# A change to a kernel

A Trainium2 kernel in raw Bass for eight cores. Each change is traced through the code before it is run; then its result is given, and at the end why.

## The inputs

From the reference program:

~~~python
D_MODEL = 1024
BATCH = 16
SEQ = 2048
DEPTH = 1
CONV_WIDTH = D_MODEL
CONV_KERNEL = 31
GLA_HEADS = 4
GLA_KEY_DIM = D_MODEL // 2
GLA_VAL_DIM = D_MODEL
GLA_DK = GLA_KEY_DIM // GLA_HEADS
GLA_DV = GLA_VAL_DIM // GLA_HEADS
GATE_RANK = 16
GATE_TEMP = 16.0
CHUNK = 64
EPS = 1e-6
IN_SIZES = (CONV_WIDTH, CONV_WIDTH, CONV_WIDTH,
            GLA_KEY_DIM, GLA_KEY_DIM, GLA_VAL_DIM, GATE_RANK, GLA_VAL_DIM,
            D_MODEL, D_MODEL)
IN_SPLITS = tuple(int(s) for s in np.cumsum(IN_SIZES)[:-1])
IN_WIDTH = int(sum(IN_SIZES))
kernel_name = "hybrid_conformer_conv_gla_gated_merge"
def setup_inputs(seed: int = 0) -> dict:
    key = jax.random.key(seed)
    ks = jax.random.split(key, 16)
    f32 = jnp.float32
    nrm = lambda k, shape, scale: jax.random.normal(k, shape, f32) * scale
    L = DEPTH
    return {
        "x": jax.random.normal(ks[0], (BATCH, SEQ, D_MODEL), f32),
        "norm_g": 1.0 + nrm(ks[1], (L, D_MODEL), 0.02),
        "w_in": nrm(ks[2], (L, D_MODEL, IN_WIDTH), D_MODEL ** -0.5),
        "conv_w": nrm(ks[3], (L, CONV_KERNEL, CONV_WIDTH), CONV_KERNEL ** -0.5),
        "conv_b": nrm(ks[4], (L, CONV_WIDTH), 0.02),
        "conv_ln_g": 1.0 + nrm(ks[5], (L, CONV_WIDTH), 0.02),
        "conv_ln_b": nrm(ks[6], (L, CONV_WIDTH), 0.02),
        "w_conv_out": nrm(ks[7], (L, CONV_WIDTH, D_MODEL), CONV_WIDTH ** -0.5),
        "gate_w2": nrm(ks[8], (L, GATE_RANK, GLA_KEY_DIM), GATE_RANK ** -0.5),
        "gate_b": nrm(ks[9], (L, GLA_KEY_DIM), 0.1),
        "gla_norm_g": 1.0 + nrm(ks[10], (L, GLA_DV), 0.02),
        "w_gla_out": nrm(ks[11], (L, GLA_VAL_DIM, D_MODEL), GLA_VAL_DIM ** -0.5),
        "w_out": nrm(ks[12], (L, D_MODEL, D_MODEL), D_MODEL ** -0.5),
        "final_g": 1.0 + nrm(ks[13], (D_MODEL,), 0.02),
    }
~~~

## The kernel

This version passes the check below. Parts that the changes do not touch are left out, as marked.

~~~python
import numpy as np
from contextlib import ExitStack
import concourse.bass as bass
import concourse.mybir as mybir
from concourse.bass_utils import run_bass_kernel_spmd
F32 = mybir.dt.float32
BF16 = mybir.dt.bfloat16
AF = mybir.ActivationFunctionType
ALU = mybir.AluOpType
ENGS = ("pe", "act", "dve", "pool", "sp")
D = 1024
SEQ = 2048
NCORE = 8
TOK_CORE = 4096
T = 512
NT = TOK_CORE // T
TPS = SEQ // T
EPS = 1e-6
NR = 18
KTAPS = 31
U_CG = lambda c: 2 * c
U_CV = lambda c: 2 * c + 1
U_V = lambda half: 16 + 4 * half
U_CONV = lambda c: 24 + c
U_Q = lambda h: 32 + h
U_K = lambda h: 36 + h
U_GR = lambda half: 40 + 4 * half
U_CZ = lambda c: 48 + c
U_MC = lambda c: 56 + c
U_WCO = lambda c: 64 if c == 0 else 63 + 3 * c
U_MG = lambda c: 65 if c == 0 else 64 + 3 * c
U_WGO = lambda c: 68 + 3 * c if c < 7 else 87
U_WO = lambda half: 88 + 4 * half
N_U = 96
class Buf:
    __slots__ = ("name", "w", "r")
    def __init__(self, name):
        self.name = name
        self.w = None
        self.r = {}
class Op:
    __slots__ = ("eng", "fn", "waits", "marked", "clock", "idx", "dma_sem", "dma_val")
class Sched:
    def __init__(self):
        self.prog = {e: [] for e in ENGS}
        self.clock = {e: {} for e in ENGS}
        self.dma_cnt = {}
        self._dma_clock = {}
        self.n_waits = 0
    def op(self, eng, fn, reads=(), writes=(), dma_sem=None):
        is_dma = dma_sem is not None
        deps = {}
        def add(tok, raw):
            if tok is None:
                return
            if tok[0] == "e" and tok[1] == eng and not is_dma and not raw and eng == "pe":
                return
            k = (tok[0], tok[1])
            if deps.get(k, -1) < tok[2]:
                deps[k] = tok[2]
        for b in reads:
            add(b.w, True)
        for b in writes:
            add(b.w, False)
            for kk, vv in b.r.items():
                add((kk[0], kk[1], vv), False)
        clk = self.clock[eng]
        o = Op()
        o.eng = eng
        o.fn = fn
        o.waits = []
        o.marked = False
        o.dma_sem = dma_sem
        o.idx = len(self.prog[eng])
        for k, v in deps.items():
            if clk.get(k, -1) >= v:
                continue
            o.waits.append((k, v))
            self.n_waits += 1
            if k[0] == "e":
                src = self.prog[k[1]][v]
                src.marked = True
                src_clock = src.clock
            else:
                src_clock = self._dma_clock[(k[1], v)]
            for kk, vv in src_clock.items():
                if clk.get(kk, -1) < vv:
                    clk[kk] = vv
            if clk.get(k, -1) < v:
                clk[k] = v
        if is_dma:
            val = self.dma_cnt.get(dma_sem, 0) + 16
            self.dma_cnt[dma_sem] = val
            o.dma_val = val
            tok = ("d", dma_sem, val)
            self._dma_clock[(dma_sem, val)] = dict(clk)
        else:
            tok = ("e", eng, o.idx)
        o.clock = dict(clk)
        self.prog[eng].append(o)
        for b in reads:
            b.r[(tok[0], tok[1])] = tok[2]
        for b in writes:
            b.w = tok
            b.r = {}
        return tok
    def finalize_counts(self):
        self.cnts = {}
        for e in ENGS:
            c = 0
            lst = []
            for o in self.prog[e]:
                if o.marked:
                    c += 1
                lst.append(c)
            self.cnts[e] = lst
# ... lines 117 to 130 left out
def build_nc(n_tiles=NT):
    nc = bass.Bass("TRN2", target_bir_lowering=False)
    x_d = nc.dram_tensor("x", [TOK_CORE, D], F32, kind="ExternalInput").ap()
    w_f = nc.dram_tensor("w", [N_U, 128, 1024], F32, kind="ExternalInput").ap()
    pp_d = nc.dram_tensor("pp", [128, 40], F32, kind="ExternalInput").ap()
    gw2_d = nc.dram_tensor("gw2", [128, 512], F32, kind="ExternalInput").ap()
    ng_d = nc.dram_tensor("ng", [D], F32, kind="ExternalInput").ap()
    fg_d = nc.dram_tensor("fg", [D], F32, kind="ExternalInput").ap()
    cst_d = nc.dram_tensor("cst", [128, 512], F32, kind="ExternalInput").ap()
    out_d = nc.dram_tensor("out", [TOK_CORE, D], F32, kind="ExternalOutput").ap()
    w_b = nc.dram_tensor("w_b", [N_U, 128, 1024], BF16, kind="Internal").ap()
    usc_t = nc.dram_tensor("usc", [4, 128, 544], BF16, kind="Internal")
    usc = usc_t.ap()
    S = Sched()
    dma_sem_names = []
    def newsem(name):
        dma_sem_names.append(name)
        return name
    with ExitStack() as es:
        def sb(name, shape, dt):
            return es.enter_context(nc.sbuf_tensor("sb_" + name, shape, dt))
        def ps(name, shape, dt):
            return es.enter_context(nc.psum_tensor("ps_" + name, shape, dt))
# ... lines 154 to 156 left out
        maskb = sb("maskb", [128, 128], BF16)
        onesb = sb("onesb", [128, 128], BF16)
        scanm = sb("scanm", [128, 512], BF16)
        Gn = sb("Gn", [128, D], F32)
        Gf = sb("Gf", [128, D], F32)
        pp = sb("pp", [128, 40], F32)
# ... lines 163 to 176 left out
        halo = sb("halo", [128, 8, 32], BF16)
        U1 = sb("U1", [128, 8, T], F32)
        sgr = sb("sgr", [128, 4, D], BF16)
        vT = sb("vT", [128, 4, D], BF16)
        yb = sb("yb", [128, 8, T], BF16)
        qs = sb("qs", [128, 4, T], BF16)
        ks = sb("ks", [128, 4, T], BF16)
        Tst = sb("Tst", [128, 4, 256], F32)
        Rbf = sb("Rbf", [128, 2, 4, 256], BF16)
        ssx = sb("ssx", [128, 16], F32)
        sso = sb("sso", [128, 4, 4], F32)
        tail = sb("tail", [128, 4], F32)
        gar = sb("gar", [128, 4, 4], F32)
        FP = sb("FP", [128, 10, 512], F32)
        HP = sb("HP", [128, 4, 512], BF16)
        junk = sb("junk", [128, 256], BF16)
        pb = [ps("pb%d" % i, [128, 512], F32) for i in range(6)]
        pb6 = ps("pb6", [128, 1024], BF16)
        pb7 = ps("pb7", [128, 512], F32)
        pb = pb + [pb6, pb7]
        eng_sems = {e: es.enter_context(nc.semaphore("s_" + e)) for e in ENGS}
        B = {}
        def mk(name, n=None):
            if n is None:
                B[name] = Buf(name)
            else:
                B[name] = [Buf("%s%d" % (name, i)) for i in range(n)]
        for nm in ["cst", "identb", "maskb", "onesb", "scanm", "Gn", "Gf", "pp", "gw2", "glr", "wglr",
                   "tail", "gar", "junk"]:
            mk(nm)
        mk("halo", 8); mk("ssx", 16); mk("sso", 4); mk("Tst", 4)
        mk("wn", NR); mk("xa", 2); mk("hb", 2); mk("hT", 2); mk("u", 4)
        mk("U1", 8); mk("aconv", 8); mk("sgr", 4); mk("vT", 4); mk("agla", 4); mk("yb", 8)
        mk("qs", 4); mk("ks", 4); mk("on", 2); mk("kts", 2); mk("atm", 2)
        mk("FP", 10); mk("HP", 4); mk("pb", 8)
        mk("w_b", N_U)
        mk("outdone", 4)
        B["Rbf"] = [[Buf("Rbf%d_%d" % (i, h)) for h in range(4)] for i in range(2)]
        B["u4"] = [[Buf("u4_%d_%d" % (i, g)) for g in range(4)] for i in range(8)]
        mk("usc", 4)
        PB = B["pb"]
        U4ALL = [b for l in B["u4"] for b in l]
        OVER = B["aconv"] + B["agla"] + B["on"] + B["kts"] + B["atm"]
        def handoff(srcs, dsts):
            for d in dsts:
                for s_ in srcs:
                    toks = dict(s_.r)
                    if s_.w is not None:
                        toks[(s_.w[0], s_.w[1])] = max(toks.get((s_.w[0], s_.w[1]), -1), s_.w[2])
                    for kk, vv in toks.items():
                        if d.r.get(kk, -1) < vv:
                            d.r[kk] = vv
# ... lines 229 to 232 left out
        S.op("sp", lambda e: e.dma_start(out=Gf[:], in_=fg_d.partition_broadcast(128)), writes=[B["Gf"]],
             dma_sem=newsem("c_gf"))
        S.op("pool", lambda e: e.dma_start(out=gw2[:], in_=gw2_d), writes=[B["gw2"]], dma_sem=newsem("c_gw"))
        cast_pos = [0]
        def issue_casts(upto, step=4):
            upto = min(upto, N_U)
            while cast_pos[0] < upto:
                a = cast_pos[0]
                b_ = min(a + step, upto)
                S.op("pool", lambda e, a=a, b_=b_: e.dma_start(out=w_b[a:b_], in_=w_f[a:b_]),
                     writes=B["w_b"][a:b_], dma_sem=newsem("cn%d" % a))
                cast_pos[0] = b_
# ... lines 245 to 247 left out
        S.op("dve", lambda e: e.tensor_scalar(out=pp[:, 32:36], in0=pp[:, 32:36], scalar1=-1.0, scalar2=0.0,
                                              op0=ALU.mult, op1=ALU.add), reads=[B["pp"]], writes=[B["pp"]])
        S.op("dve", lambda e: e.memset(scanm[:], 1.0), writes=[B["scanm"]])
        S.op("dve", lambda e: e.memset(scanm[:].rearrange("p (c t) -> p c t", c=4)[:, :, 0:1], 0.0),
             reads=[B["scanm"]], writes=[B["scanm"]])
        S.op("dve", lambda e: e.memset(u[:], 0.0), writes=B["u"])
        S.op("dve", lambda e: e.memset(onesb[:], 1.0), writes=[B["onesb"]])
        nar_sems = [newsem("wn%d" % i) for i in range(NR)]
        loaded = [0]
        n_total = n_tiles * N_U
        def ensure(g):
            lim = min(g, n_total)
            while loaded[0] < lim:
                m = loaded[0]
                slot = m % NR
                uid = m % N_U
                assert B["w_b"][uid].w is not None, ("cast not issued", uid)
                S.op("sp", lambda e, slot=slot, uid=uid: e.dma_start(out=wn[:, slot, :], in_=w_b[uid]),
                     reads=[B["w_b"][uid]], writes=[B["wn"][slot]], dma_sem=nar_sems[slot])
                loaded[0] += 1
        last = [-1]
        def units(t, uid, n):
            g = t * N_U + uid
            assert g == last[0] + 1, (uid, last[0] - t * N_U)
            last[0] = g + n - 1
            ensure(g + NR)
            return [(wn[:, (g + i) % NR, :], B["wn"][(g + i) % NR]) for i in range(n)]
        def unit(t, uid):
            return units(t, uid, 1)[0]
        pj = {"set": [0, 1], "i": 0}
        def set_pbanks(banks):
            pj["set"] = list(banks)
            pj["i"] = 0
        def next_pbank():
            pj["i"] = (pj["i"] + 1) % len(pj["set"])
            return pj["set"][pj["i"]]
        def proj_fm(t, uid, hbuf):
            wap, wbuf = unit(t, uid)
            bi = next_pbank()
            for kc in range(8):
                S.op("pe", lambda e, bi=bi, kc=kc, wap=wap: e.matmul(
                    pb[bi][:], lhsT=wap[:, kc * 128:(kc + 1) * 128], rhs=hT[:, hbuf, kc, :],
                    start=(kc == 0), stop=(kc == 7)),
                    reads=[wbuf, B["hT"][hbuf]], writes=[PB[bi]])
            return bi
        def proj_from(t, uid, src, srcbufs, perk=False):
            wap, wbuf = unit(t, uid)
            bi = next_pbank()
            for kc in range(8):
                S.op("pe", lambda e, bi=bi, kc=kc, wap=wap: e.matmul(
                    pb[bi][:], lhsT=wap[:, kc * 128:(kc + 1) * 128], rhs=src[:, kc, :],
                    start=(kc == 0), stop=(kc == 7)),
                    reads=[wbuf] + ([srcbufs[kc]] if perk else list(srcbufs)), writes=[PB[bi]])
            return bi
        xa_sems = [newsem("xa0"), newsem("xa1")]
        def pre_load(t, s):
            p = s % 2
            r0 = t * T + s * 128
            S.op("sp", lambda e, p=p, r0=r0: e.dma_start(out=xa[:, p, :], in_=x_d[r0:r0 + 128, :]),
                 writes=[B["xa"][p]], dma_sem=xa_sems[p])
        def pre_elem(t, s):
            p = s % 2
            col = (t * 4 + s) % 8
            S.op("act", lambda e, p=p, col=col: e.activation(
                out=hb[:, p, :], in_=xa[:, p, :], func=AF.Square, accum_out=ssx[:, col:col + 1]),
                reads=[B["xa"][p]], writes=[B["hb"][p], B["ssx"][col]])
            S.op("pool", lambda e, col=col: e.tensor_scalar(
                out=ssx[:, col:col + 1], in0=ssx[:, col:col + 1], scalar1=1.0 / D, scalar2=EPS,
                op0=ALU.mult, op1=ALU.add), reads=[B["ssx"][col]], writes=[B["ssx"][col]])
            S.op("pool", lambda e, col=col: e.tensor_tensor(
                out=ssx[:, col:col + 1], in0=ssx[:, col:col + 1], in1=pp[:, 26:27], op=ALU.pow),
                reads=[B["ssx"][col], B["pp"]], writes=[B["ssx"][col]])
            S.op("dve", lambda e, p=p, col=col: e.scalar_tensor_tensor(
                out=hb[:, p, :], in0=xa[:, p, :], scalar=ssx[:, col:col + 1], in1=Gn[:],
                op0=ALU.mult, op1=ALU.mult),
                reads=[B["xa"][p], B["ssx"][col], B["Gn"]], writes=[B["hb"][p]])
        def pre_pe(t, s):
            p = s % 2
            hbuf = t % 2
            for c in range(8):
                S.op("pe", lambda e, p=p, c=c: e.transpose(
                    out=pb6[:, c * 128:(c + 1) * 128], in_=hb[:, p, c * 128:(c + 1) * 128], identity=identb[:]),
                    reads=[B["hb"][p], B["identb"]], writes=[PB[6]])
            S.op("act", lambda e, hbuf=hbuf, s=s: e.activation(
                out=hT[:, hbuf, :, s * 128:(s + 1) * 128],
                in_=pb6[:].rearrange("p (c t) -> p c t", c=8), func=AF.Copy),
                reads=[PB[6]], writes=[B["hT"][hbuf]])
        xr_sems = [newsem("xr%d" % i) for i in range(4)]
        out_sems = [newsem("o%d" % i) for i in range(4)]
        u4_sems = [[newsem("u4s_%d_%d" % (i, g)) for g in range(4)] for i in range(8)]
        usc_sems = [newsem("usc%d" % i) for i in range(4)]
        MU, RS = 8, 9
        def glu(t, c):
            hbuf = t % 2
            ub = c % 4
            th = 8 + c % 2
            bg = proj_fm(t, U_CG(c), hbuf)
            S.op("act", lambda e, bg=bg, th=th: e.activation(out=FP[:, th, :], in_=pb[bg][:], func=AF.Tanh, scale=0.5),
                 reads=[PB[bg]], writes=[B["FP"][th]])
            bv = proj_fm(t, U_CV(c), hbuf)
            S.op("pool", lambda e, ub=ub, c=c: e.tensor_copy(out=u[:, ub, 0:30], in_=halo[:, c, 0:30]),
                 reads=[B["halo"][c]], writes=[B["u"][ub]])
            S.op("dve", lambda e, bv=bv, th=th, ub=ub: e.scalar_tensor_tensor(
                out=u[:, ub, 30:542], in0=FP[:, th, :], scalar=1.0, in1=pb[bv][:], op0=ALU.add, op1=ALU.mult),
                reads=[PB[bv], B["FP"][th]], writes=[B["u"][ub]])
            S.op("pool", lambda e, ub=ub, c=c: e.tensor_copy(out=halo[:, c, 0:30], in_=u[:, ub, 512:542]),
                 reads=[B["u"][ub]], writes=[B["halo"][c]])
            S.op("sp", lambda e, ub=ub: e.dma_start(out=usc[ub], in_=u[:, ub, :]),
                 reads=[B["u"][ub]], writes=[B["usc"][ub]], dma_sem=usc_sems[ub])
        def shift(c):
            ub = c % 4
            for g in range(4):
                src = bass.AP(usc_t, ub * 128 * 544 + g, [[544, 32], [32 * 544, 4], [1, 540]])
                S.op("sp", lambda e, c=c, g=g, src=src: e.dma_start(
                    out=u4[32 * g:32 * g + 32, c, :, 0:540], in_=src),
                    reads=[B["usc"][ub]], writes=[B["u4"][c][g]], dma_sem=u4_sems[c][g])
        def conv_mm(t, c):
            wap, wbuf = unit(t, U_CONV(c))
            cbk = c % 4
            for j in range(8):
                for b in range(4):
                    S.op("pe", lambda e, cbk=cbk, j=j, b=b, c=c, wap=wap: e.matmul(
                        pb[cbk][32 * b:32 * b + 32, :], lhsT=wap[:, b * 256 + j * 32:b * 256 + j * 32 + 32],
                        rhs=u4[:, c, b, 4 * j:4 * j + 512],
                        start=(j == 0), stop=(j == 7), tile_position=(0, 32 * b)),
                        reads=[wbuf] + B["u4"][c], writes=[PB[cbk]])
            S.op("act", lambda e, cbk=cbk, c=c: e.activation(
                out=U1[:, c, :], in_=pb[cbk][:], func=AF.Identity, scale=0.5, bias=pp[:, c:c + 1]),
                reads=[PB[cbk], B["pp"]], writes=[B["U1"][c]])
            vsq = 2 + c % 2
            S.op("act", lambda e, cbk=cbk, c=c, vsq=vsq: e.activation(
                out=HP[:, vsq, :], in_=pb[cbk][:], func=AF.Square, scale=0.5, bias=pp[:, c:c + 1]),
                reads=[PB[cbk], B["pp"]], writes=[B["HP"][vsq]])
            vbi = c % 2
            S.op("dve", lambda e, c=c, vbi=vbi: e.tensor_copy(out=HP[:, vbi, :], in_=U1[:, c, :]),
                 reads=[B["U1"][c]], writes=[B["HP"][vbi]])
        def conv_stat(c):
            for q, hp in ((4, c % 2), (5, 2 + c % 2)):
                for b in range(4):
                    S.op("pe", lambda e, hp=hp, c=c, b=b, q=q: e.matmul(
                        pb[q][32 * b:32 * b + 32, :], lhsT=onesb[:, 32 * b:32 * b + 32], rhs=HP[:, hp, :],
                        start=(c == 0), stop=(c == 7), tile_position=(0, 32 * b)),
                        reads=[B["onesb"], B["HP"][hp]], writes=[PB[q]])
        def conv_rstd():
            S.op("dve", lambda e: e.tensor_scalar(out=FP[:, MU, :], in0=pb[4][:], scalar1=1.0 / D, scalar2=0.0,
                                                  op0=ALU.mult, op1=ALU.add),
                 reads=[PB[4]], writes=[B["FP"][MU]])
            S.op("dve", lambda e: e.tensor_tensor(out=FP[:, RS, :], in0=FP[:, MU, :], in1=FP[:, MU, :], op=ALU.mult),
                 reads=[B["FP"][MU]], writes=[B["FP"][RS]])
            S.op("dve", lambda e: e.scalar_tensor_tensor(out=FP[:, RS, :], in0=pb[5][:], scalar=1.0 / D,
                                                         in1=FP[:, RS, :], op0=ALU.mult, op1=ALU.subtract),
                 reads=[PB[5], B["FP"][RS]], writes=[B["FP"][RS]])
            S.op("act", lambda e: e.activation(out=FP[:, RS, :], in_=FP[:, RS, :], func=AF.Ln, bias=pp[:, 30:31]),
                 reads=[B["FP"][RS], B["pp"]], writes=[B["FP"][RS]])
            S.op("act", lambda e: e.activation(out=FP[:, RS, :], in_=FP[:, RS, :], func=AF.Exp, scale=-0.5),
                 reads=[B["FP"][RS]], writes=[B["FP"][RS]])
        def ln(c):
            S.op("pool", lambda e, c=c: e.tensor_tensor(out=U1[:, c, :], in0=U1[:, c, :], in1=FP[:, MU, :],
                                                        op=ALU.subtract),
                 reads=[B["U1"][c], B["FP"][MU]], writes=[B["U1"][c]])
            S.op("dve", lambda e, c=c: e.tensor_tensor(out=U1[:, c, :], in0=U1[:, c, :], in1=FP[:, RS, :],
                                                       op=ALU.mult),
                 reads=[B["U1"][c], B["FP"][RS]], writes=[B["U1"][c]])
            S.op("act", lambda e, c=c: e.activation(out=U1[:, c, :], in_=U1[:, c, :], func=AF.Silu,
                                                    scale=pp[:, 8 + c:9 + c], bias=pp[:, 16 + c:17 + c]),
                 reads=[B["U1"][c], B["pp"]], writes=[B["U1"][c]])
        def cz(t, c):
            bz = proj_fm(t, U_CZ(c), t % 2)
            S.op("act", lambda e, bz=bz, c=c: e.activation(out=aconv[:, c, :], in_=pb[bz][:], func=AF.Silu),
                 reads=[PB[bz]], writes=[B["aconv"][c]])
            S.op("dve", lambda e, c=c: e.tensor_tensor(out=aconv[:, c, :], in0=U1[:, c, :], in1=aconv[:, c, :],
                                                       op=ALU.mult),
                 reads=[B["U1"][c], B["aconv"][c]], writes=[B["aconv"][c]])
        def mc(t, c):
            bm = proj_fm(t, U_MC(c), t % 2)
            S.op("act", lambda e, bm=bm, c=c: e.activation(out=yb[:, c, :], in_=pb[bm][:], func=AF.Tanh, scale=0.5),
                 reads=[PB[bm]], writes=[B["yb"][c]])
        def gate_in(t):
            hbuf = t % 2
            bi = next_pbank()
            S.op("pe", lambda e: e.drain())
            for kc in range(8):
                q = kc % 4
                S.op("pe", lambda e, bi=bi, kc=kc, q=q: e.matmul(
                    pb[bi][32 * q:32 * q + 32, :], lhsT=wglr[:, kc * 32:kc * 32 + 32], rhs=hT[:, hbuf, kc, :],
                    start=(kc < 4), stop=(kc >= 4), tile_position=(0, 32 * q)),
                    reads=[B["wglr"], B["hT"][hbuf]], writes=[PB[bi]])
            S.op("pe", lambda e: e.drain())
            S.op("act", lambda e, bi=bi: e.activation(out=glr[:], in_=pb[bi][:], func=AF.Copy),
                 reads=[PB[bi]], writes=[B["glr"]])
        def gate_z(t):
            for h in range(4):
                bi = next_pbank()
                S.op("pe", lambda e, bi=bi, h=h: e.matmul(pb[bi][:], lhsT=gw2[:, h * 128:(h + 1) * 128], rhs=glr[:],
                                                          start=True, stop=True),
                     reads=[B["glr"], B["gw2"]], writes=[PB[bi]])
                S.op("act", lambda e, bi=bi, h=h: e.activation(out=FP[:, 4 + h, :], in_=pb[bi][:], func=AF.Exp,
                                                               scale=-1.0, bias=pp[:, 32 + h:33 + h]),
                     reads=[PB[bi], B["pp"]], writes=[B["FP"][4 + h]])
            f4 = FP[:, 4:8, :].rearrange("p a t -> p (a t)")
            S.op("act", lambda e: e.activation(out=f4, in_=f4, func=AF.Ln, bias=1.0),
                 reads=B["FP"][4:8], writes=B["FP"][4:8])
# ... lines 450 to 454 left out
        def decay_scan(h):
            S.op("dve", lambda e: e.tensor_tensor_scan(
                out=FP[:, 4 + h, :], data0=scanm[:], data1=FP[:, 4 + h, :], initial=0.0, op0=ALU.mult, op1=ALU.add),
                reads=[F4[h], B["scanm"]], writes=[F4[h]])
        def decay_sub(h):
            a = slice(4 * h, 4 * h + 4)
            S.op("dve", lambda e: e.tensor_tensor(out=x3[:, a, :], in0=f3[:, a, :],
                                                  in1=f3[:, a, 63:64].to_broadcast([128, 4, 128]),
                                                  op=ALU.subtract), reads=[F4[h]], writes=[X4[h]])
        def decay_exp():
# ... lines 465 to 475 left out
            S.op("act", lambda e: e.activation(out=gar[:], in_=gar[:], func=AF.Exp, scale=-1.0 / 16.0),
                 reads=[B["gar"]], writes=[B["gar"]])
        def wide_tm(t, uid, dst, dstb, func, split):
            hbuf = t % 2
            half = (uid - (U_V(0) if split else U_GR(0))) // 4
            sl = units(t, uid, 4)
            for s in range(4):
                bi = next_pbank()
                for kc in range(8):
                    wap, wbuf = sl[kc // 2]
                    S.op("pe", lambda e, bi=bi, kc=kc, s=s, wap=wap: e.matmul(
                        pb[bi][:], lhsT=hT[:, hbuf, kc, s * 128:(s + 1) * 128],
                        rhs=wap[:, (kc % 2) * 512:(kc % 2) * 512 + 512], start=(kc == 0), stop=(kc == 7)),
                        reads=[wbuf, B["hT"][hbuf]], writes=[PB[bi]])
                if split and (half == 0 or s % 2 == 0):
                    S.op("dve", lambda e, bi=bi, s=s, half=half: e.tensor_copy(
                        out=dst[:, s, half * 512:(half + 1) * 512], in_=pb[bi][:]),
                        reads=[PB[bi]], writes=[dstb[s]])
                else:
                    S.op("act", lambda e, bi=bi, s=s, half=half: e.activation(
                        out=dst[:, s, half * 512:(half + 1) * 512], in_=pb[bi][:], func=func),
                        reads=[PB[bi]], writes=[dstb[s]])
        def qk(t, h):
            bq = proj_fm(t, U_Q(h) if h < 4 else U_K(h - 4), t % 2)
            if h < 4:
                S.op("dve", lambda e, bq=bq, h=h: e.scalar_tensor_tensor(
                    out=qs[:, h, :], in0=pb[bq][:], scalar=float(128 ** -0.5), in1=FP[:, h, :],
                    op0=ALU.mult, op1=ALU.mult), reads=[PB[bq], B["FP"][h]], writes=[B["qs"][h]])
            else:
                S.op("dve", lambda e, bq=bq, h=h: e.tensor_tensor(
                    out=ks[:, h - 4, :], in0=pb[bq][:], in1=FP[:, h, :], op=ALU.mult),
                    reads=[PB[bq], B["FP"][h]], writes=[B["ks"][h - 4]])
        def rbf(t, s):
            p = (t * 4 + s) % 2
            for h in range(4):
                S.op("pool", lambda e, p=p, h=h, s=s: e.tensor_scalar(
                    out=Rbf[:, p, h, :], in0=Tst[:, h, :], scalar1=gar[:, h, s:s + 1], scalar2=1.0,
                    op0=ALU.mult, op1=ALU.mult),
                    reads=[B["Tst"][h], B["gar"]], writes=[B["Rbf"][p][h]])
        def gla_a(t, s):
            cs = slice(s * 128, (s + 1) * 128)
            p = s % 2
            for h in range(4):
                S.op("pe", lambda e, h=h: e.matmul(pb[4][:, h * 128:(h + 1) * 128], lhsT=ks[:, h, cs],
                                                   rhs=qs[:, h, cs], start=True, stop=True),
                     reads=[B["ks"][h], B["qs"][h]], writes=[PB[4]])
            for h in range(4):
                S.op("pe", lambda e, h=h: e.transpose(out=pb6[:, h * 128:(h + 1) * 128], in_=ks[:, h, cs],
                                                      identity=identb[:]),
                     reads=[B["ks"][h], B["identb"]], writes=[PB[6]])
            S.op("dve", lambda e, p=p: e.tensor_tensor(
                out=atm[:, p, :].rearrange("p (h t) -> p h t", h=4), in0=pb[4][:].rearrange("p (h t) -> p h t", h=4),
                in1=maskb[:].unsqueeze(1).to_broadcast([128, 4, 128]), op=ALU.mult),
                reads=[PB[4], B["maskb"]], writes=[B["atm"][p]])
            S.op("act", lambda e, p=p: e.activation(out=kts[:, p, :], in_=pb6[:, 0:512], func=AF.Copy),
                 reads=[PB[6]], writes=[B["kts"][p]])
        def gla_b(t, s):
            cs = slice(s * 128, (s + 1) * 128)
            p = s % 2
            rp = (t * 4 + s) % 2
            for h in range(4):
                ob, oc = h // 2, (h % 2) * 256
                S.op("pe", lambda e, h=h, ob=ob, oc=oc: e.matmul(
                    pb[ob][:, oc:oc + 256], lhsT=atm[:, p, h * 128:(h + 1) * 128],
                    rhs=vT[:, s, h * 256:(h + 1) * 256], start=True, stop=False),
                    reads=[B["vT"][s], B["atm"][p]], writes=[PB[ob]])
                S.op("pe", lambda e, h=h, ob=ob, oc=oc: e.matmul(
                    pb[ob][:, oc:oc + 256], lhsT=qs[:, h, cs], rhs=Rbf[:, rp, h, :], start=False, stop=True),
                    reads=[B["Rbf"][rp][h], B["qs"][h]], writes=[PB[ob]])
            for h in range(4):
                kb, kc0 = 2 + h // 2, (h % 2) * 256
                S.op("pe", lambda e, h=h, kb=kb, kc0=kc0: e.matmul(
                    pb[kb][:, kc0:kc0 + 256], lhsT=kts[:, p, h * 128:(h + 1) * 128],
                    rhs=vT[:, s, h * 256:(h + 1) * 256], start=True, stop=True),
                    reads=[B["kts"][p], B["vT"][s]], writes=[PB[kb]])
            for h in range(4):
                kb, kc0 = 2 + h // 2, (h % 2) * 256
                S.op("dve", lambda e, h=h, kb=kb, kc0=kc0: e.scalar_tensor_tensor(
                    out=Tst[:, h, :], in0=Tst[:, h, :], scalar=gar[:, h, s:s + 1],
                    in1=pb[kb][:, kc0:kc0 + 256], op0=ALU.mult, op1=ALU.add),
                    reads=[B["Tst"][h], B["gar"], PB[kb]], writes=[B["Tst"][h]])
            if s < 3:
                rbf(t, s + 1)
            for h in range(4):
                ob, oc = h // 2, (h % 2) * 256
                S.op("act", lambda e, h=h, ob=ob, oc=oc: e.activation(
                    out=junk[:], in_=pb[ob][:, oc:oc + 256], func=AF.Square, accum_out=sso[:, s, h:h + 1]),
                    reads=[PB[ob]], writes=[B["junk"], B["sso"][s]])
            S.op("pool", lambda e: e.tensor_scalar(
                out=sso[:, s, :], in0=sso[:, s, :], scalar1=1.0 / 256, scalar2=EPS,
                op0=ALU.mult, op1=ALU.add), reads=[B["sso"][s]], writes=[B["sso"][s]])
            S.op("pool", lambda e: e.tensor_tensor(
                out=sso[:, s, :], in0=sso[:, s, :], in1=pp[:, 26:30], op=ALU.pow),
                reads=[B["sso"][s], B["pp"]], writes=[B["sso"][s]])
            for h in range(4):
                ob, oc = h // 2, (h % 2) * 256
                S.op("dve", lambda e, h=h, ob=ob, oc=oc: e.scalar_tensor_tensor(
                    out=on[:, p, h * 256:(h + 1) * 256], in0=pb[ob][:, oc:oc + 256], scalar=sso[:, s, h:h + 1],
                    in1=sgr[:, s, h * 256:(h + 1) * 256], op0=ALU.mult, op1=ALU.mult),
                    reads=[PB[ob], B["sso"][s], B["sgr"][s]], writes=[B["on"][p]])
        def gla_c(t, s):
            cs = slice(s * 128, (s + 1) * 128)
            p = s % 2
            for c in range(8):
                S.op("pe", lambda e, c=c: e.transpose(out=pb6[:, c * 128:(c + 1) * 128],
                                                      in_=on[:, p, c * 128:(c + 1) * 128], identity=identb[:]),
                     reads=[B["on"][p], B["identb"]], writes=[PB[6]])
            ov = pb6[:].rearrange("p (h c t) -> p h c t", h=4, c=2)
            av = agla[:, :, cs].rearrange("p (h c) t -> p h c t", c=2)
            for c2 in range(2):
                S.op("act", lambda e, c2=c2, ov=ov, av=av: e.activation(
                    out=av[:, :, c2, :], in_=ov[:, :, c2, :], func=AF.Copy, scale=pp[:, 24 + c2:25 + c2]),
                    reads=[PB[6], B["pp"]], writes=[B["agla"][s]])
        def u1v(s):
            return U1[:, 2 * s:2 * s + 2, :].rearrange("p a t -> p (a t)")
        def xr_load(t, s):
            r0 = t * T + s * 128
            S.op("sp", lambda e: e.dma_start(out=u1v(s), in_=x_d[r0:r0 + 128, :]),
                 writes=B["U1"][2 * s:2 * s + 2], dma_sem=xr_sems[s])
        def store(t, s):
            r0 = t * T + s * 128
            S.op("sp", lambda e: e.dma_start(out=out_d[r0:r0 + 128, :], in_=u1v(s)),
                 reads=B["U1"][2 * s:2 * s + 2], writes=[B["outdone"][s]], dma_sem=out_sems[s])
        def fin(t, s):
            col = 8 + (t * 4 + s) % 8
            ub = B["U1"][2 * s:2 * s + 2]
            hv = HP[:, 0:2, :].rearrange("p a t -> p (a t)")
            S.op("act", lambda e: e.activation(out=hv, in_=u1v(s), func=AF.Square, accum_out=ssx[:, col:col + 1]),
                 reads=ub, writes=[B["HP"][0], B["HP"][1], B["ssx"][col]])
            S.op("pool", lambda e: e.tensor_scalar(
                out=ssx[:, col:col + 1], in0=ssx[:, col:col + 1], scalar1=1.0 / D, scalar2=EPS,
                op0=ALU.mult, op1=ALU.add), reads=[B["ssx"][col]], writes=[B["ssx"][col]])
            S.op("pool", lambda e: e.tensor_tensor(
                out=ssx[:, col:col + 1], in0=ssx[:, col:col + 1], in1=pp[:, 26:27], op=ALU.pow),
                reads=[B["ssx"][col], B["pp"]], writes=[B["ssx"][col]])
            S.op("dve", lambda e: e.scalar_tensor_tensor(
                out=u1v(s), in0=u1v(s), scalar=ssx[:, col:col + 1], in1=Gf[:], op0=ALU.mult, op1=ALU.mult),
                reads=ub + [B["ssx"][col], B["Gf"]], writes=ub)
        def wout(t, more):
            def mm(bi, sl, s, kc):
                wap, wbuf = sl[kc // 2]
                S.op("pe", lambda e: e.matmul(
                    pb[bi][:], lhsT=yb[:, kc, s * 128:(s + 1) * 128],
                    rhs=wap[:, (kc % 2) * 512:(kc % 2) * 512 + 512], start=(kc == 0), stop=(kc == 7)),
                    reads=[wbuf, B["yb"][kc]], writes=[PB[bi]])
            def add(bi, half, s):
                ub = B["U1"][2 * s + half]
                S.op("dve", lambda e: e.scalar_tensor_tensor(
                    out=U1[:, 2 * s + half, :], in0=pb[bi][:], scalar=0.5, in1=U1[:, 2 * s + half, :],
                    op0=ALU.mult, op1=ALU.add), reads=[PB[bi], ub], writes=[ub])
            if more:
                gate_in(t + 1)
            sl = units(t, U_WO(0), 4)
            b01 = [next_pbank(), next_pbank()]
            for s in range(2):
                for kc in range(7):
                    mm(b01[s], sl, s, kc)
            for s in range(2):
                mm(b01[s], sl, s, 7)
                add(b01[s], 0, s)
            if more:
                gate_z(t + 1)
            for s in (2, 3):
                bi = next_pbank()
                for kc in range(8):
                    mm(bi, sl, s, kc)
                add(bi, 0, s)
            sl = units(t, U_WO(1), 4)
            for s in range(4):
                bi = next_pbank()
                for kc in range(8):
                    mm(bi, sl, s, kc)
                add(bi, 1, s)
                fin(t, s)
        def tile(t):
            hbuf = t % 2
            more = t + 1 < n_tiles
            if t % TPS == 0:
                S.op("pool", lambda e: e.memset(halo[:], 0.0), writes=B["halo"])
                S.op("pool", lambda e: e.memset(Tst[:], 0.0), writes=B["Tst"])
                S.op("pool", lambda e: e.memset(tail[:], 0.0), writes=[B["tail"]])
            handoff(OVER, U4ALL)
            set_pbanks([0, 1, 2, 3, 4, 5, 7])
            for c in range(8):
                if t == 0:
                    issue_casts(2 * c + 2 + NR + 8)
                glu(t, c)
                if c < 4:
                    decay_scan(c)
                else:
                    decay_sub(c - 4)
                if t > 0 and c in (0, 1, 2):
                    store(t - 1, c)
                    if c == 2:
                        store(t - 1, 3)
                if c >= 1:
                    shift(c - 1)
            if t == 0:
                issue_casts(N_U)
            decay_exp()
            shift(7)
            wide_tm(t, U_V(0), vT, B["vT"], AF.Copy, True)
            wide_tm(t, U_V(1), vT, B["vT"], AF.Copy, True)
            S.op("pe", lambda e: e.drain())
            for c in range(9):
                if c < 8:
                    conv_mm(t, c)
                if c >= 1:
                    conv_stat(c - 1)
            S.op("pe", lambda e: e.drain())
            handoff(U4ALL, OVER)
            conv_rstd()
            set_pbanks([0, 1, 2, 3, 7])
            for h in range(8):
                qk(t, h)
                if h < 4:
                    ln(h)
            rbf(t, 0)
            for c in range(4, 8):
                ln(c)
            wide_tm(t, U_GR(0), sgr, B["sgr"], AF.Silu, False)
            wide_tm(t, U_GR(1), sgr, B["sgr"], AF.Silu, False)
            set_pbanks([5, 7])
            nf = [0]
            def filler():
                i = nf[0]
                nf[0] += 1
                if i < 8:
                    cz(t, i)
                else:
                    mc(t, i - 8)
            for s in range(4):
                gla_a(t, s)
                filler()
                if s > 0:
                    gla_c(t, s - 1)
                gla_b(t, s)
                for _ in range(3):
                    filler()
                if more and s == 1:
                    pre_load(t + 1, 0)
                    pre_load(t + 1, 1)
                if s >= 2:
                    xr_load(t, 2 * s - 4)
                    xr_load(t, 2 * s - 3)
            set_pbanks([0, 1, 2, 3, 4, 5, 7])
            def g_wco(c):
                by = proj_from(t, U_WCO(c), aconv, B["aconv"], True)
                t1 = 2 + c % 2
                S.op("dve", lambda e, by=by, t1=t1, c=c: e.scalar_tensor_tensor(
                    out=FP[:, t1, :], in0=yb[:, c, :], scalar=1.0, in1=pb[by][:], op0=ALU.add, op1=ALU.mult),
                    reads=[PB[by], B["yb"][c]], writes=[B["FP"][t1]])
            def g_mg(c):
                bm = proj_fm(t, U_MG(c), hbuf)
                g2 = c % 2
                S.op("act", lambda e, bm=bm, g2=g2: e.activation(out=FP[:, g2, :], in_=pb[bm][:], func=AF.Tanh,
                                                                 scale=0.5),
                     reads=[PB[bm]], writes=[B["FP"][g2]])
            def g_wgo(c):
                by = proj_from(t, U_WGO(c), agla, B["agla"])
                g2, t1 = c % 2, 2 + c % 2
                S.op("dve", lambda e, by=by, g2=g2: e.scalar_tensor_tensor(
                    out=FP[:, g2, :], in0=FP[:, g2, :], scalar=1.0, in1=pb[by][:], op0=ALU.add, op1=ALU.mult),
                    reads=[PB[by], B["FP"][g2]], writes=[B["FP"][g2]])
                S.op("pool", lambda e, c=c, t1=t1, g2=g2: e.tensor_tensor(out=yb[:, c, :], in0=FP[:, t1, :],
                                                                          in1=FP[:, g2, :], op=ALU.add),
                     reads=[B["FP"][t1], B["FP"][g2]], writes=[B["yb"][c]])
            for c in range(8):
                g_wco(c)
                g_mg(c)
                if c == 0:
                    gla_c(t, 3)
                else:
                    g_wgo(c - 1)
                if more:
# ... lines 751 to 760 left out
        issue_casts(8, 2)
        for s_ in range(4):
            pre_elem(0, s_)
            if s_ < 2:
                pre_load(0, s_ + 2)
            pre_pe(0, s_)
        issue_casts(NR + 4)
        set_pbanks([0, 1, 2, 3, 4, 5, 7])
        gate_in(0)
        gate_z(0)
        for t in range(n_tiles):
            tile(t)
        for s_ in range(4):
            store(n_tiles - 1, s_)
        S.op("sp", None, reads=B["outdone"], writes=B["outdone"])
        S.finalize_counts()
        dma_sems = {n: es.enter_context(nc.semaphore(n)) for n in dma_sem_names}
        with nc.Block() as block:
            @block.tensor
            def _(e):
                S.replay("pe", e, eng_sems, dma_sems)
            @block.scalar
            def _(e):
                S.replay("act", e, eng_sems, dma_sems)
            @block.vector
            def _(e):
                S.replay("dve", e, eng_sems, dma_sems)
            @block.gpsimd
            def _(e):
                S.replay("pool", e, eng_sems, dma_sems)
            @block.sync
            def _(e):
                S.replay("sp", e, eng_sems, dma_sems)
    return nc, S
def _unit(W, col0, ncols, width):
    blk = np.zeros((1024, width), np.float32)
    blk[:, :ncols] = W[:, col0:col0 + ncols]
    return blk.reshape(8, 128, width).transpose(1, 0, 2).reshape(128, 8 * width)
# ... lines 799 to 824 left out
def _const_tables():
    j = np.arange(128)[:, None]
    i = np.arange(128)[None, :]
    ident = (j == i).astype(np.float32)
    le = (j <= i).astype(np.float32)
    return np.concatenate([ident, le], axis=1).astype(np.float32)
# ... lines 831 to 835 left out
    pp = np.zeros((128, 40), np.float32)
# ... lines 837 to 852 left out
def kernel(x, norm_g, w_in, conv_w, conv_b, conv_ln_g, conv_ln_b, w_conv_out,
           gate_w2, gate_b, gla_norm_g, w_gla_out, w_out, final_g):
    in_maps = _prep_inputs(x, norm_g, w_in, conv_w, conv_b, conv_ln_g, conv_ln_b, w_conv_out,
                           gate_w2, gate_b, gla_norm_g, w_gla_out, w_out, final_g)
    nc, _ = build_nc()
    res = run_bass_kernel_spmd(nc, in_maps, core_ids=list(range(NCORE)))
    out = np.stack([np.asarray(r["out"], dtype=np.float32) for r in res.results], axis=0)
    return out.reshape(16, SEQ, D)
~~~

## The check

Each version is built for the chip and then run in the instruction-level simulator with its race detector on. The run must end, and the outputs must be finite and agree with the reference within bounds. A version can fail by a data race, a semaphore race, a deadlock, NaN or inf, wrong values, a read of memory that it has not written, or a refusal by the build. The simulator fills memory that was never written with NaN and refuses most reads of bytes that still belong to an earlier tile. The race detector takes semaphore waits and drains, with what follows from them, as order. Queue order serves between TensorE's matmuls and transposes, except in the row-tile case below; on another engine it does not order a compute instruction's write after an earlier compute instruction's read, whatever the distance. It also counts as data races, when nothing orders them, two engines on one PSUM bank and 32-partition quadrant, reads included; two matmuls from different row tiles of one tiling mode into one bank and quadrant; and two Pool instructions in which different Q7 cores both read or both write the same 16 partitions, the cores being counted from each operand's start partition. A wait on an engine's compute instruction covers its earlier compute instructions. Most reads of SBUF or PSUM bytes last written under another tensor's name are refused, padding included.

## Change 1, to the kernel above

~~~diff
--- before.py
+++ after.py
@@ -190,6 +190,7 @@
         FP = sb("FP", [128, 10, 512], F32)
         HP = sb("HP", [128, 4, 512], BF16)
         junk = sb("junk", [128, 256], BF16)
+        sqb = sb("sqb", [128, 2, 512], F32)
         pb = [ps("pb%d" % i, [128, 512], F32) for i in range(6)]
         pb6 = ps("pb6", [128, 1024], BF16)
         pb7 = ps("pb7", [128, 512], F32)
@@ -208,7 +209,7 @@
         mk("wn", NR); mk("xa", 2); mk("hb", 2); mk("hT", 2); mk("u", 4)
         mk("U1", 8); mk("aconv", 8); mk("sgr", 4); mk("vT", 4); mk("agla", 4); mk("yb", 8)
         mk("qs", 4); mk("ks", 4); mk("on", 2); mk("kts", 2); mk("atm", 2)
-        mk("FP", 10); mk("HP", 4); mk("pb", 8)
+        mk("FP", 10); mk("sqb", 2); mk("HP", 4); mk("pb", 8)
         mk("w_b", N_U)
         mk("outdone", 4)
         B["Rbf"] = [[Buf("Rbf%d_%d" % (i, h)) for h in range(4)] for i in range(2)]
@@ -277,7 +278,7 @@
         pj = {"set": [0, 1], "i": 0}
         def set_pbanks(banks):
             pj["set"] = list(banks)
-            pj["i"] = 0
+            pj["i"] = -1
         def next_pbank():
             pj["i"] = (pj["i"] + 1) % len(pj["set"])
             return pj["set"][pj["i"]]
@@ -337,6 +338,8 @@
         u4_sems = [[newsem("u4s_%d_%d" % (i, g)) for g in range(4)] for i in range(8)]
         usc_sems = [newsem("usc%d" % i) for i in range(4)]
         MU, RS = 8, 9
+        S1, S2 = 8, 9
+        CBK = [0, 1, 2, 3, 5, 7]
         def glu(t, c):
             hbuf = t % 2
             ub = c % 4
@@ -363,7 +366,7 @@
                     reads=[B["usc"][ub]], writes=[B["u4"][c][g]], dma_sem=u4_sems[c][g])
         def conv_mm(t, c):
             wap, wbuf = unit(t, U_CONV(c))
-            cbk = c % 4
+            cbk = CBK[c % 6]
             for j in range(8):
                 for b in range(4):
                     S.op("pe", lambda e, cbk=cbk, j=j, b=b, c=c, wap=wap: e.matmul(
@@ -371,23 +374,31 @@
                         rhs=u4[:, c, b, 4 * j:4 * j + 512],
                         start=(j == 0), stop=(j == 7), tile_position=(0, 32 * b)),
                         reads=[wbuf] + B["u4"][c], writes=[PB[cbk]])
-            S.op("act", lambda e, cbk=cbk, c=c: e.activation(
-                out=U1[:, c, :], in_=pb[cbk][:], func=AF.Identity, scale=0.5, bias=pp[:, c:c + 1]),
+            sq, sqbuf = (FP[:, S2, :], B["FP"][S2]) if c == 0 else (sqb[:, c % 2, :], B["sqb"][c % 2])
+            S.op("act", lambda e: e.activation(
+                out=sq, in_=pb[cbk][:], func=AF.Square, scale=0.5, bias=pp[:, c:c + 1]),
+                reads=[PB[cbk], B["pp"]], writes=[sqbuf])
+            S.op("dve", lambda e: e.tensor_scalar(
+                out=U1[:, c, :], in0=pb[cbk][:], scalar1=0.5, scalar2=pp[:, c:c + 1], op0=ALU.mult, op1=ALU.add),
                 reads=[PB[cbk], B["pp"]], writes=[B["U1"][c]])
-            vsq = 2 + c % 2
-            S.op("act", lambda e, cbk=cbk, c=c, vsq=vsq: e.activation(
-                out=HP[:, vsq, :], in_=pb[cbk][:], func=AF.Square, scale=0.5, bias=pp[:, c:c + 1]),
-                reads=[PB[cbk], B["pp"]], writes=[B["HP"][vsq]])
-            vbi = c % 2
-            S.op("dve", lambda e, c=c, vbi=vbi: e.tensor_copy(out=HP[:, vbi, :], in_=U1[:, c, :]),
-                 reads=[B["U1"][c]], writes=[B["HP"][vbi]])
-        def conv_stat(c):
-            for q, hp in ((4, c % 2), (5, 2 + c % 2)):
-                for b in range(4):
-                    S.op("pe", lambda e, hp=hp, c=c, b=b, q=q: e.matmul(
-                        pb[q][32 * b:32 * b + 32, :], lhsT=onesb[:, 32 * b:32 * b + 32], rhs=HP[:, hp, :],
-                        start=(c == 0), stop=(c == 7), tile_position=(0, 32 * b)),
-                        reads=[B["onesb"], B["HP"][hp]], writes=[PB[q]])
+            if c >= 1:
+                a, abuf = (U1[:, 0, :], B["U1"][0]) if c == 1 else (FP[:, S1, :], B["FP"][S1])
+                S.op("dve", lambda e: e.tensor_tensor(out=FP[:, S1, :], in0=a, in1=U1[:, c, :], op=ALU.add),
+                     reads=[abuf, B["U1"][c]], writes=[B["FP"][S1]])
+                S.op("pool", lambda e: e.tensor_tensor(out=FP[:, S2, :], in0=FP[:, S2, :], in1=sq, op=ALU.add),
+                     reads=[B["FP"][S2], sqbuf], writes=[B["FP"][S2]])
+        def conv_stat():
+            for i, sl in ((0, S1), (1, S2)):
+                S.op("dve", lambda e, i=i, sl=sl: e.tensor_copy(out=HP[:, 2 * i, :], in_=FP[:, sl, :]),
+                     reads=[B["FP"][sl]], writes=[B["HP"][2 * i]])
+                S.op("dve", lambda e, i=i, sl=sl: e.tensor_tensor(out=HP[:, 2 * i + 1, :], in0=FP[:, sl, :],
+                                                                  in1=HP[:, 2 * i, :], op=ALU.subtract),
+                     reads=[B["FP"][sl], B["HP"][2 * i]], writes=[B["HP"][2 * i + 1]])
+            for i in range(2):
+                for k in range(2):
+                    S.op("pe", lambda e, i=i, k=k: e.matmul(pb[4 + i][:], lhsT=onesb[:], rhs=HP[:, 2 * i + k, :],
+                                                            start=(k == 0), stop=(k == 1)),
+                         reads=[B["onesb"], B["HP"][2 * i + k]], writes=[PB[4 + i]])
         def conv_rstd():
             S.op("dve", lambda e: e.tensor_scalar(out=FP[:, MU, :], in0=pb[4][:], scalar1=1.0 / D, scalar2=0.0,
                                                   op0=ALU.mult, op1=ALU.add),
@@ -567,6 +578,8 @@
             S.op("pool", lambda e: e.tensor_tensor(
                 out=sso[:, s, :], in0=sso[:, s, :], in1=pp[:, 26:30], op=ALU.pow),
                 reads=[B["sso"][s], B["pp"]], writes=[B["sso"][s]])
+        def gla_on(t, s):
+            p = s % 2
             for h in range(4):
                 ob, oc = h // 2, (h % 2) * 256
                 S.op("dve", lambda e, h=h, ob=ob, oc=oc: e.scalar_tensor_tensor(
@@ -608,6 +621,9 @@
             S.op("pool", lambda e: e.tensor_tensor(
                 out=ssx[:, col:col + 1], in0=ssx[:, col:col + 1], in1=pp[:, 26:27], op=ALU.pow),
                 reads=[B["ssx"][col], B["pp"]], writes=[B["ssx"][col]])
+        def fin_b(t, s):
+            col = 8 + (t * 4 + s) % 8
+            ub = B["U1"][2 * s:2 * s + 2]
             S.op("dve", lambda e: e.scalar_tensor_tensor(
                 out=u1v(s), in0=u1v(s), scalar=ssx[:, col:col + 1], in1=Gf[:], op0=ALU.mult, op1=ALU.mult),
                 reads=ub + [B["ssx"][col], B["Gf"]], writes=ub)
@@ -647,6 +663,8 @@
                     mm(bi, sl, s, kc)
                 add(bi, 1, s)
                 fin(t, s)
+                if s >= 2:
+                    fin_b(t, s - 2)
         def tile(t):
             hbuf = t % 2
             more = t + 1 < n_tiles
@@ -660,14 +678,14 @@
                 if t == 0:
                     issue_casts(2 * c + 2 + NR + 8)
                 glu(t, c)
+                if t > 0 and c < 2:
+                    fin_b(t - 1, 2 + c)
                 if c < 4:
                     decay_scan(c)
                 else:
                     decay_sub(c - 4)
-                if t > 0 and c in (0, 1, 2):
+                if t > 0 and c < 4:
                     store(t - 1, c)
-                    if c == 2:
-                        store(t - 1, 3)
                 if c >= 1:
                     shift(c - 1)
             if t == 0:
@@ -677,21 +695,21 @@
             wide_tm(t, U_V(0), vT, B["vT"], AF.Copy, True)
             wide_tm(t, U_V(1), vT, B["vT"], AF.Copy, True)
             S.op("pe", lambda e: e.drain())
-            for c in range(9):
-                if c < 8:
-                    conv_mm(t, c)
-                if c >= 1:
-                    conv_stat(c - 1)
+            for c in range(8):
+                conv_mm(t, c)
             S.op("pe", lambda e: e.drain())
             handoff(U4ALL, OVER)
-            conv_rstd()
-            set_pbanks([0, 1, 2, 3, 7])
+            set_pbanks([2, 3, 7, 0, 1])
             for h in range(8):
                 qk(t, h)
-                if h < 4:
-                    ln(h)
+                if h == 1:
+                    conv_stat()
+                if h == 2:
+                    conv_rstd()
+                if h >= 3:
+                    ln(h - 3)
             rbf(t, 0)
-            for c in range(4, 8):
+            for c in range(5, 8):
                 ln(c)
             wide_tm(t, U_GR(0), sgr, B["sgr"], AF.Silu, False)
             wide_tm(t, U_GR(1), sgr, B["sgr"], AF.Silu, False)
@@ -704,13 +722,18 @@
                     cz(t, i)
                 else:
                     mc(t, i - 8)
+            gla_a(t, 0)
+            filler()
             for s in range(4):
-                gla_a(t, s)
+                gla_b(t, s)
                 filler()
-                if s > 0:
-                    gla_c(t, s - 1)
-                gla_b(t, s)
-                for _ in range(3):
+                if s < 3:
+                    gla_a(t, s + 1)
+                gla_on(t, s)
+                filler()
+                filler()
+                if s < 3:
+                    gla_c(t, s)
                     filler()
                 if more and s == 1:
                     pre_load(t + 1, 0)
@@ -718,7 +741,7 @@
                 if s >= 2:
                     xr_load(t, 2 * s - 4)
                     xr_load(t, 2 * s - 3)
-            set_pbanks([0, 1, 2, 3, 4, 5, 7])
+            set_pbanks([5, 7, 4, 2, 3, 0, 1])
             def g_wco(c):
                 by = proj_from(t, U_WCO(c), aconv, B["aconv"], True)
                 t1 = 2 + c % 2
@@ -771,6 +794,8 @@
         for t in range(n_tiles):
             tile(t)
         for s_ in range(4):
+            if s_ >= 2:
+                fin_b(n_tiles - 1, s_)
             store(n_tiles - 1, s_)
         S.op("sp", None, reads=B["outdone"], writes=B["outdone"])
         S.finalize_counts()
~~~

### Trace

1. The hunks, in order.
- New SBUF tensor `sqb` [128,2,512] F32, 4096 bytes per partition, with two Bufs.
- `set_pbanks` starts at -1, so the first bank handed out is the first of the list.
- `S1, S2 = 8, 9` (the same FP slots as `MU, RS` and glu's `th`); `CBK = [0,1,2,3,5,7]`.
- `conv_mm`: bank from `CBK`; Square on act into FP[9] or `sqb`; `U1[c]` written by a dve `tensor_scalar`; running sums in FP[8] (dve) and FP[9] (pool).
- `conv_stat`: bf16 high and low parts into HP[0..3]; two full matmuls each into pb4 and pb5.
- `gla_on` split off `gla_b`; `fin_b` split off `fin`.
- `wout` calls `fin_b(t, s-2)`; the tile head calls `fin_b(t-1, 2+c)`; one store per c.
- `tile`: stat, rstd and ln interleaved with `qk`; new bank lists; GLA loop reordered.
- Epilogue: `fin_b` for s = 2, 3 before the stores.

2. `_pack_weights`, `_prep_inputs`, `decay_exp`, `replay`, the end of `tile` and several allocations are left out, so the SBUF total cannot be formed; `sqb` adds 4 KiB.

3. How `S.op` orders accesses. A read adds `b.w`. A write adds `b.w` and every token in `b.r`. A read only records itself: `b.r[(tok[0], tok[1])] = tok[2]`. No read ever waits on another read. The diff must therefore be searched for two engines that both only read one PSUM bank.

4. `conv_mm`, c = 0, `cbk = CBK[0] = 0`. TensorE issues 32 matmuls (j 0..7, b 0..3) into `pb[0][32*b:32*b+32, :]`, and `PB[0].w` becomes the last of them. Two readers follow:
- act: `in_=pb[cbk][:], func=AF.Square`, `reads=[PB[cbk], B["pp"]], writes=[sqbuf]`.
- dve: `in0=pb[cbk][:]`, `reads=[PB[cbk], B["pp"]], writes=[B["U1"][c]]`.
Before the change both readers were on act. Now they are two engines over all 128 partitions of the same bank. Does any wait order them?

5. Waits of the dve op at t = 0, c = 0. `PB[0].w` is the matmul. `pp.w` is the setup. `U1[0]` brings its earlier writer and readers; these may include users in the omitted `decay_exp` lines, but all were recorded before this act Square existed. None of these tokens is the Square. The matmul's clock cannot contain the Square either, because the Square waits on that matmul. The Square's own waits are `PB[0].w`, `pp`, and FP[9]'s last writer and reader from `glu(t,7)` (`th = 9`), which are also earlier. So both ops are released by the same matmul and nothing orders them. The Trainium skill, page "PSUM — Partial Sum Buffer", states that two engines on one bank and quadrant collide, a ScalarE read with a VectorE read included, and that colliding readers mostly get wrong data. The check counts this as a data race. It is a property of the program, not of timing.

6. Later trips. At c = 1 (bank 1) the Square writes `sqb[1]` and the dve op writes `U1[1]`. The dve add after it reads `U1[0]` and `U1[1]` only. Only the pool add reads `sq`, so dve never waits on act here. The same unordered pair occurs on banks 2, 3, 5, 7 for c = 2..5, and on banks 0 and 1 again for c = 6, 7. Reuse of bank 0 at c = 6 is ordered, since the matmul's write takes both tokens from `PB[0].r`.

7. Operands. The dve `tensor_scalar` has one PSUM input, an immediate and an SBUF pointer scalar `pp[:, c:c+1]`. The pool add touches FP and `sqb`, both SBUF and both starting at partition 0, so each Q7 core keeps its own partitions. The lambdas close over `sq`, `cbk`, `a` and `c`, which are locals of one `conv_mm` call and are bound once. No ground for a build refusal appears in these lines.

8. First writers. FP[9] is written by the Square at c = 0 and read by pool at c = 1. FP[8] is first written at c = 1 from `U1[0] + U1[1]`, then accumulated. `sqb[1]` is written at c = 1 and `sqb[0]` at c = 2, each before its pool read. The rewrite of `sqb[1]` at c = 3 waits on the pool read held in `r`.

9. `conv_stat` and `conv_rstd`. HP[0] = bf16(S1), HP[1] = the remainder, and HP[2], HP[3] likewise for S2. The matmuls with `onesb` sum over 128 partitions with `start=(k == 0)`, giving totals over 1024 channels. pb5 was the conv bank of c = 4; the write to `PB[5]` waits on both its readers. `qk` uses [2,3,7,0,1], so pb4 and pb5 stay untouched between h = 1 and h = 2. `conv_rstd` overwrites FP[8] and FP[9] after the split has read them, through the Buf's `r` entries. `qk` reads FP[0..7] only. `ln` runs 0..4 for h = 3..7, then 5..7: all eight, each after rstd.

10. GLA loop. Fillers: 1 + 4 + 4 + 4 + 3 = 16, that is eight `cz` then eight `mc`, in unit order, so the assert in `units` holds. `cz(7)` is filler 7, inside s = 1 (fillers 5..8), before `xr_load` overwrites U1 at s = 2. Between `gla_b(s)` and `gla_on(s)` only banks 5, 7, 4 and 6 are written, so pb0 and pb1 survive. The dve read of `pb[ob]` in `gla_on` reads `sso[s]`, written by pool after the act Squares, which orders it after act on that bank. `gla_a(s+1)` writes `atm` and `kts` of the other parity. In pb6 the `kts` copy precedes the `gla_c(s)` transposes via `PB[6].r`. `gla_c(t,3)` still runs at c = 0 of the merge loop.

11. `fin_b` and stores. `wout` scales s = 0, 1. The next tile scales s = 2 at c = 0 and s = 3 at c = 1, ahead of `store(t-1, 2)` and `store(t-1, 3)` at c = 2, 3. `col = 8 + (t*4+s) % 8` matches `fin`. `decay_sub(0)` at c = 4 writes `x3`, whose definition is left out, after all four stores are issued. The epilogue scales s = 2, 3 of the last tile.

12. Weighing. The printed lines give one fault: act and dve both read `pb[cbk]` in `conv_mm` with no wait between them. It is first met at tile 0, c = 0, bank 0, and is present on every schedule. The only earlier changes in tile 0 are the bank rotation, which the PB Bufs track, and 4 KiB more SBUF, a smaller and unquantified risk of a build refusal. The forecast is a data race, as a PSUM bank conflict.

Verdict before the run: it fails with a data race (chance of passing: 4 in 100).

### Result

The version failed with a data race.

~~~text
PsumBankConflict: PSUM bank conflict (core 0): DVE READ(ps_pb0) and the earlier Activation READ(ps_pb0) both use PSUM bank 0, partitions 0-31, and nothing orders them: the earlier instruction is Activation instruction #28 and engine DVE is only synchronized with Activation instructions through #26.
Prior Instruction I-10971 : ACT Activation out=[dt.float32@sb_FP_set+4608:[[5120, 128], [1, 512]]] in=[dt.float32@ps_pb0_set:[[512, 128], [1, 512]], dt.float32@sb_pp_set:[[40, 128], [1, 1]], 0.5, 0] func=ActivationFunctionType.Square  update:S[s_act]++1
Current Instruction I-13109 : DVE TensorScalarPtr out=[dt.float32@sb_U1_set:[[4096, 128], [1, 512]]] in=[dt.float32@ps_pb0_set:[[512, 128], [1, 512]], 0.5, dt.float32@sb_pp_set:[[40, 128], [1, 1]]] op0=AluOpType.mult reverse0=False op1=AluOpType.add reverse1=False apply_transpose=False is_tensor_scalar_addr=False is_scalar_tensor_tensor=False is_tensor_tensor_scan=False negate_second_output=False  update:S[s_dve]++1
~~~

## Trying a fix

Step 5 of the trace found this fault. The message's Activation #28 is the Square of `conv_mm` on `pb[cbk]`, bank 0. The DVE `tensor_scalar` is ordered only through #26. Adding `sqbuf` to its reads supplies the missing wait.

~~~diff
--- before.py
+++ after.py
@@ -381,5 +381,5 @@
             S.op("dve", lambda e: e.tensor_scalar(
                 out=U1[:, c, :], in0=pb[cbk][:], scalar1=0.5, scalar2=pp[:, c:c + 1], op0=ALU.mult, op1=ALU.add),
-                reads=[PB[cbk], B["pp"]], writes=[B["U1"][c]])
+                reads=[PB[cbk], B["pp"], sqbuf], writes=[B["U1"][c]])
             if c >= 1:
                 a, abuf = (U1[:, 0, :], B["U1"][0]) if c == 1 else (FP[:, S1, :], B["FP"][S1])
~~~

The Square writes `sqbuf`, so the DVE operation now waits for it on all eight channels. Later writers of `sqbuf` wait for the recorded DVE token, which adds order but no cycle, since every wait points back in recording order. No memory is added. The other banks read by both engines, 0 and 1 in the GLA part, are ordered through `sso`. The remaining risk is a second fault in the reordered loops or in left-out lines. Chance of passing: 88 in 100.

The patched version passed the check.

The run confirms that one added read of `sqbuf` closes the reported conflict and that no further fault stops the check; the patched version was not run on a chip. The patch cures the fault: the DVE read of each conv bank now waits for the Square. It gives up the overlap of those two reads, which the rule forbids on one bank, and keeps the rest of the change.

## Why change 1 failed

The rule: two engines may not access one PSUM bank and 32-partition quadrant unordered, reads included. It stands in the check's text and in the Trainium skill, page "PSUM — Partial Sum Buffer".

In the original passing kernel both readers of `pb[cbk]` were on act, so only one engine read the bank.

A chip would likely be harmed whenever the two reads overlap: the same page reports `PSUM_COLLISION` (status 1004) and mostly wrong data for a ScalarE read against a VectorE read; not run on a chip.

The trace in hindsight. Step 5 decided it, built on step 3's rule that reads never wait on reads; both hold.

Step 2 left the SBUF total unformed; the build accepted the version, which settles step 12's doubt about `sqb`. Step 5 leaned on the left-out `decay_exp` for `U1[0]`'s earlier users, and step 11 on the left-out `x3`; both said so. The repeats on banks 1, 2, 3, 5, 7 in step 6 are the same fault, not reported in the failing run, and the added read orders them too. The patched version keeps the lines of steps 8 to 11 unchanged, and its pass agrees with those steps.

To carry over. When a change leaves one PSUM bank and quadrant with accesses from two engines, two reads included, check whether any wait orders them. A scheduler in which a read waits only for the last writer leaves two reads unordered unless another buffer's wait orders them.
